# A change to a kernel

A Trainium2 kernel in Tile for eight cores. Each change is traced through the code before it is run; then its result is given, and at the end why.

## The inputs

From the reference program:

~~~python
D_MODEL = 1024
BATCH = 1
SEQ = 1024
DEPTH = 2
GRID_W = 64
CTX_LEN = 256
W_CONV = D_MODEL
W_LRU = D_MODEL
W_EVEN = W_CONV + W_LRU
N_LRU_HEADS = 8
LRU_HEAD_DIM = W_LRU // N_LRU_HEADS
CONV_WIDTH = 31
CONV_PAD = (15, 15)
SHORT_CONV_WIDTH = 4
SHORT_CONV_PAD = (2, 1)
LRU_C = 8.0
W_POOL = 2 * D_MODEL
POOL_WINDOWS = (2, 4, 8, 16)
N_POOL_GROUPS = len(POOL_WINDOWS)
POOL_GROUP_DIM = W_POOL // N_POOL_GROUPS
N_EVEN = (DEPTH + 1) // 2
N_ODD = DEPTH // 2
RMS_EPS = 1e-6
LN_EPS = 1e-5
kernel_name = "hybrid_conv_rglru_pool_prefix_dit"
_drawn_inputs = setup_float32
def setup_float32(seed: int = 0) -> dict:
    key = jax.random.key(0)
    ks = jax.random.split(key, 32)
    f32 = jnp.float32
    def nrm(k, shape, s):
        return s * jax.random.normal(k, shape, f32)
    ua = jax.random.uniform(ks[20], (N_EVEN, 2, W_LRU), f32, 0.9, 0.999)
    pa = ua ** (1.0 / LRU_C)
    lam = jnp.log(pa) - jnp.log1p(-pa)
    return {
        "x": nrm(ks[0], (BATCH, SEQ, D_MODEL), 1.0),
        "c": nrm(ks[1], (BATCH, D_MODEL), 1.0),
        "ctx": nrm(ks[2], (BATCH, CTX_LEN, D_MODEL), 1.0),
        "c_ctx": nrm(ks[3], (D_MODEL,), 1.0),
        "norm_g": 1.0 + nrm(ks[4], (DEPTH, D_MODEL), 0.1),
        "mod_w": nrm(ks[5], (DEPTH, D_MODEL, 3 * D_MODEL), 0.5 * D_MODEL ** -0.5),
        "mod_b": nrm(ks[6], (DEPTH, 3 * D_MODEL), 0.02),
        "ev_w_in": nrm(ks[7], (N_EVEN, D_MODEL, 3 * W_CONV + 2 * W_LRU), D_MODEL ** -0.5),
        "ev_conv_w": nrm(ks[8], (N_EVEN, CONV_WIDTH, W_CONV), CONV_WIDTH ** -0.5),
        "ev_conv_b": nrm(ks[9], (N_EVEN, W_CONV), 0.02),
        "ev_ln_g": 1.0 + nrm(ks[10], (N_EVEN, W_CONV), 0.1),
        "ev_ln_b": nrm(ks[11], (N_EVEN, W_CONV), 0.02),
        "ev_sconv_w": nrm(ks[12], (N_EVEN, SHORT_CONV_WIDTH, W_LRU), SHORT_CONV_WIDTH ** -0.5),
        "ev_sconv_b": nrm(ks[13], (N_EVEN, W_LRU), 0.02),
        "ev_w_r": nrm(ks[14], (N_EVEN, 2, N_LRU_HEADS, LRU_HEAD_DIM, LRU_HEAD_DIM), LRU_HEAD_DIM ** -0.5),
        "ev_b_r": nrm(ks[15], (N_EVEN, 2, W_LRU), 0.02),
        "ev_w_i": nrm(ks[16], (N_EVEN, 2, N_LRU_HEADS, LRU_HEAD_DIM, LRU_HEAD_DIM), LRU_HEAD_DIM ** -0.5),
        "ev_b_i": nrm(ks[17], (N_EVEN, 2, W_LRU), 0.02),
        "ev_lam": lam,
        "ev_w_out": nrm(ks[18], (N_EVEN, W_EVEN, D_MODEL), W_EVEN ** -0.5),
        "od_w_in": nrm(ks[21], (N_ODD, D_MODEL, 2 * W_POOL), D_MODEL ** -0.5),
        "od_w_grp": nrm(ks[22], (N_ODD, N_POOL_GROUPS, POOL_GROUP_DIM, POOL_GROUP_DIM), POOL_GROUP_DIM ** -0.5),
        "od_scale": 1.0 + nrm(ks[23], (N_ODD, W_POOL), 0.1),
        "od_w_out": nrm(ks[24], (N_ODD, W_POOL, D_MODEL), W_POOL ** -0.5),
        "final_g": 1.0 + nrm(ks[25], (D_MODEL,), 0.1),
    }
def setup_float32(seed=0):
    import zlib
    import numpy as np
    out = dict(_drawn_inputs(seed))
    spreads = {}
    factors = {'ctx': 9.584,
     'ev_conv_b': 8.0,
     'ev_ln_g': 6.256,
     'ev_ln_b': 32.485,
     'ev_b_r': 51.438,
     'ev_b_i': 25.016,
     'od_scale': 3.492}
    for name, (base, spread) in spreads.items():
        noise = np.random.default_rng([zlib.crc32(name.encode()), seed]).standard_normal(out[name].shape)
        drawn = base * np.exp(spread * noise) if base else spread * noise
        out[name] = __import__('jax').numpy.asarray(drawn.astype(out[name].dtype))
    for name, factor in factors.items():
        out[name] = (out[name] * factor).astype(out[name].dtype)
    return out
def setup_inputs():
    return {k: jnp.asarray(v).astype(jnp.bfloat16) for k, v in setup_float32(0).items()}
~~~

## The kernel

This version passes the check below.

~~~python
import numpy as np
import ml_dtypes
from concourse import mybir
import concourse.bass as bass
BF = mybir.dt.bfloat16
F = mybir.dt.float32
AF = mybir.ActivationFunctionType
OP = mybir.AluOpType
ALL = ("core_a", "core_b", "hbm")
GROUPS = [list(range(8))]
def input_shard_spec():
    return {
        "x": (None, ALL, None),
        "ctx": (None, ALL, None),
        "mod_w": (None, None, ALL),
        "mod_b": (None, ALL),
        "ev_conv_w": (None, None, ALL),
        "ev_conv_b": (None, ALL),
        "ev_sconv_w": (None, None, ALL),
        "ev_sconv_b": (None, ALL),
        "ev_w_r": (None, None, ALL, None, None),
        "ev_w_i": (None, None, ALL, None, None),
        "ev_b_r": (None, None, ALL),
        "ev_b_i": (None, None, ALL),
        "ev_lam": (None, None, ALL),
    }
def _constants():
    ident = np.zeros((128, 144), np.float32)
    ident[np.arange(128), 8 + np.arange(128)] = 1.0
    mask = np.zeros((128, 32), np.float32)
    mask[np.arange(128), np.arange(128) % 32] = 1.0
    early = np.concatenate([ident, mask], axis=1)
    pools = []
    for w in (2, 4, 8, 16):
        m = np.zeros((128, 128), np.float32)
        for t in range(128):
            r, s = divmod(t, 64)
            lo, hi = max(s - w // 2, 0), min(s + w // 2, 64)
            m[r * 64 + lo:r * 64 + hi, t] += 1.0 / (hi - lo)
            m[t, t] -= 1.0
        pools.append(m)
    late = np.concatenate(pools, axis=1)
    return early.astype(ml_dtypes.bfloat16), late.astype(ml_dtypes.bfloat16)
def kernel(tc, ins, outs):
    engines = {mybir.EngineType.PE, mybir.EngineType.Activation, mybir.EngineType.DVE,
               mybir.EngineType.Pool, mybir.EngineType.SP}
    with tc.manual_schedule(engines=engines):
        _emit(tc, ins, outs)
def _emit(tc, ins, outs):
    nc = tc.nc
    V, S, P, T, Q = nc.vector, nc.scalar, nc.gpsimd, nc.tensor, nc.sync
    out = outs[0]
    ins = {k: v[tuple(slice(None) for _ in v.shape)] for k, v in ins.items()}
    early_np, late_np = _constants()
    early_d = nc.inline_tensor(early_np, name="c_early")
    late_d = nc.inline_tensor(late_np, name="c_late")
    sb = tc.sbuf_pool(name="sb", bufs=1)
    pool = sb.__enter__()
    se = tc.sbuf_pool(name="se", bufs=1)
    cur = [se.__enter__()]
    def keep(shape, dt, name, tag=None):
        return pool.tile(shape, dt, name=name, tag=tag or name)
    def tile(shape, dt, name, tag=None):
        return cur[0].tile(shape, dt, name=name, tag=tag or name)
    DEP = mybir.DependencyInfo(mybir.DependencyClass.Sync, mybir.DependencyReason.DATA)
    def after(inst, marker):
        tc.add_manual_dep(inst.ins, marker.ins.name, DEP, reason="DMA queue order")
        return inst
    modv = [keep([128, 8, 6], F, "modv%d" % l) for l in range(2)]
    hT = tile([128, 8, 8, 128], BF, "hT")
    hcT = tile([128, 8, 256], BF, "hcT")
    ucT = keep([128, 8, 128], BF, "ucT")
    ybT = keep([128, 8, 128], BF, "ybT")
    sgaT = keep([128, 8, 128], BF, "sgaT")
    coll = tc.collective(replica_groups=GROUPS, sems=10,
                         shared_outs=[t[:] for t in (modv[0], modv[1], hT, hcT, ucT, ybT, sgaT)])
    cc = coll.__enter__()
    sems = list(cc.sems)
    def gather(dst, src, pat):
        sem = sems.pop(0)
        inc = cc.remote_dma_broadcast_einops(dst, src, remote_sem=sem, repeat=pat)
        cc.wait_inc(sem, inc, acquire=[dst])
    def alltoall(dst, src, pat):
        sem = sems.pop(0)
        inc = cc.remote_dma_broadcast_einops(dst, src, remote_sem=sem, rearrange=pat)
        cc.wait_inc(sem, inc, acquire=[dst])
    psum = tc.psum_pool(name="ps", bufs=1)
    pp = psum.__enter__()
    def bank2(name, dt=F):
        return pp.tile([128, 1024 if dt == F else 2048], dt, name=name, tag="A", bufs=2)
    def bank1(name, dt=F):
        return pp.tile([128, 512 if dt == F else 1024], dt, name=name, tag="B", bufs=4)
    rows_e = keep([16, 128], BF, "rows_e")
    rows_f = keep([22, 128], BF, "rows_f")
    cst = keep([128, 176], BF, "cst")
    ident = cst[:, 8:136]
    xt = keep([128, 1024], BF, "xt")
    mw0 = tile([128, 8, 384], BF, "mw0", "mw")
    ct = tile([32, 1024], BF, "ct")
    Q.dma_start(out=rows_e[0:8, :], in_=ins["c"].rearrange("o (k p) -> (o k) p", p=128))
    S.dma_start(out=xt[:], in_=ins["x"][0])
    Q.dma_start(out=rows_e[8:16, :], in_=ins["c_ctx"].rearrange("(k p) -> k p", p=128))
    S.dma_start(out=cst[:], in_=early_d[:, :])
    for h in range(2):
        Q.dma_start(out=mw0[:, 4 * h:4 * h + 4],
                    in_=ins["mod_w"][0, 512 * h:512 * h + 512].rearrange("(k p) c -> p k c", p=128))
    Q.dma_start(out=rows_f[0:16, :], in_=ins["norm_g"].rearrange("l (k p) -> (l k) p", p=128))
    Q.dma_start(out=rows_f[16:22, :], in_=ins["mod_b"].rearrange("l (k p) -> (l k) p", p=128))
    cwr = tile([31, 128], BF, "cwr")
    P.dma_start(out=cwr[:], in_=ins["ev_conv_w"][0])
    rows_l = keep([12, 128], BF, "rows_l")
    P.dma_start(out=rows_l[0:1, :], in_=ins["ev_conv_b"])
    P.dma_start(out=rows_l[1:5, :], in_=ins["ev_sconv_w"][0])
    P.dma_start(out=rows_l[5:6, :], in_=ins["ev_sconv_b"])
    P.dma_start(out=rows_l[6:8, :], in_=ins["ev_b_r"][0])
    P.dma_start(out=rows_l[8:10, :], in_=ins["ev_b_i"][0])
    P.dma_start(out=rows_l[10:12, :], in_=ins["ev_lam"][0])
    pid = nc.sync.partition_id()
    VA, VG, GA, XB, GB = range(5)
    win = tile([128, 5, 8, 128], BF, "win")
    def load_win(b):
        return Q.dma_start(
            out=win[:, b],
            in_=ins["ev_w_in"][0][:, bass.ds(pid * 128 + b * 1024, 128)].rearrange("(k p) c -> p k c", p=128))
    load_win(XB)
    Q.dma_start(out=ct[:], in_=ins["ctx"][0])
    eps_t = keep([128, 2], F, "eps_t")
    V.memset(eps_t[:, 0:1], 1e-6)
    V.memset(eps_t[:, 1:2], 1e-5)
    ones = keep([128, 128], BF, "ones")
    V.memset(ones[:], 1.0 / 1024)
    one1 = keep([128, 128], BF, "one1")
    V.memset(one1[:], 1.0)
    xbp = tile([128, 1028], BF, "xbp")
    xcp = tile([128, 260], BF, "xcp")
    V.memset(xbp[:, 0:2], 0.0)
    V.memset(xbp[:, 1026:1028], 0.0)
    V.memset(xcp[:, 0:2], 0.0)
    V.memset(xcp[:, 258:260], 0.0)
    Xg = tile([128, 4, 264], BF, "Xg")
    V.memset(Xg[:, :, 0:4], 0.0)
    V.memset(Xg[:, :, 260:264], 0.0)
    pe_ = bank1("ps_rows_e", BF)
    T.transpose(pe_[:, 0:16], rows_e[:], ident[0:16, 0:16])
    scv = tile([128, 8, 2], BF, "scv")
    S.activation(scv[:].rearrange("p k v -> p v k"), pe_[:, 0:16].rearrange("p (v k) -> p v k", v=2), AF.Silu)
    pf_ = bank1("ps_rows_f", BF)
    T.transpose(pf_[:, 0:22], rows_f[:], ident[0:22, 0:22])
    ve = keep([128, 22], F, "ve")
    V.tensor_copy(ve[:], pf_[:, 0:22])
    g_n = ve[:, 0:16].rearrange("p (l k) -> p l k", l=2)
    mb = ve[:, 16:22].rearrange("p (l j) -> p l j", l=2)
    def mod_mine(l, mw):
        ps = bank1("ps_mod%d" % l)
        for j in range(3):
            for k in range(8):
                T.matmul(ps[:, 2 * j:2 * j + 2], lhsT=mw[:, k, j * 128:(j + 1) * 128], rhs=scv[:, k, :],
                         start=(k == 0), stop=(k == 7))
        mine = keep([128, 6], F, "modm%d" % l)
        mk = V.tensor_tensor(out=mine[:].rearrange("p (j v) -> p j v", v=2),
                             in0=ps[:, 0:6].rearrange("p (j v) -> p j v", v=2),
                             in1=mb[:, l].unsqueeze(2).broadcast_to([128, 3, 2]), op=OP.add)
        gather(modv[l][:], mine[:], "R p f -> S p R f")
        return mk
    def mod_all(l):
        mv = modv[l][:].rearrange("p r (j v) -> p (r j) v", v=2)
        sc = keep([128, 8, 2], F, "mods%d" % l)
        V.scalar_tensor_tensor(out=sc[:], in0=mv[:, 8:16], scalar=1.0,
                               in1=g_n[:, l].unsqueeze(2).broadcast_to([128, 8, 2]), op0=OP.add, op1=OP.mult)
        return mv, sc
    def rstd_of(ssq, n, eps, name, parts=128):
        r = keep([128, 1], F, name)
        S.activation(r[0:parts], ssq, AF.Sqrt, scale=1.0 / n, bias=eps_t[0:parts, eps:eps + 1])
        V.reciprocal(r[0:parts], r[0:parts])
        return r
    junk = keep([128, 1024], BF, "junk")
    ssx = tile([128, 1], F, "ssx")
    S.activation(junk[:], xt[:], AF.Square, accum_out=ssx[:])
    rx = rstd_of(ssx[:], 1024, 0, "rx")
    xn = tile([128, 1024], BF, "xn", "t1")
    V.tensor_scalar(out=xn[:], in0=xt[:], scalar1=rx[:], scalar2=None, op0=OP.mult)
    mk = mod_mine(0, mw0)
    after(load_win(VG), mk)
    xps = bank1("xps", BF)
    for k in range(8):
        T.transpose(xps[:, k * 128:(k + 1) * 128], xn[:, k * 128:(k + 1) * 128], ident)
    junk2 = tile([32, 1024], BF, "junk2", "t0")
    ssc = tile([32, 1], F, "ssc")
    S.activation(junk2[:], ct[:], AF.Square, accum_out=ssc[:])
    rc = rstd_of(ssc[:], 1024, 0, "rc", 32)
    cn = tile([32, 1024], BF, "cn", "t2")
    V.tensor_scalar(out=cn[:], in0=ct[:], scalar1=rc[0:32], scalar2=None, op0=OP.mult)
    cps = bank1("cps", BF)
    for k in range(8):
        T.transpose(cps[:, k * 32:(k + 1) * 32], cn[:, k * 128:(k + 1) * 128], ident[0:32, 0:32])
    mv0, sc0 = mod_all(0)
    hmine = tile([128, 8, 128], BF, "hmine", "t3")
    for k in range(8):
        o = hmine[:, k].rearrange("p (i n) -> p i n", i=4)
        i_ = xps[:, k * 128:(k + 1) * 128].rearrange("p (n i) -> p i n", i=4)
        if k % 2 == 0:
            V.tensor_scalar(out=o, in0=i_, scalar1=sc0[:, k, 0:1], scalar2=mv0[:, k, 0:1], op0=OP.mult, op1=OP.add)
        else:
            mk = S.activation(o, i_, AF.Identity, scale=sc0[:, k, 0:1], bias=mv0[:, k, 0:1])
            gather(hT[:, k - 1:k + 1], hmine[:, k - 1:k + 1], "R p k f -> S p k R f")
    after(load_win(VA), mk)
    cmine = tile([128, 8, 32], BF, "cmine")
    for k in range(8):
        i_ = cps[:, k * 32:(k + 1) * 32]
        if k % 2 == 0:
            V.tensor_scalar(out=cmine[:, k], in0=i_, scalar1=sc0[:, k, 1:2], scalar2=mv0[:, k, 1:2], op0=OP.mult, op1=OP.add)
        else:
            S.activation(cmine[:, k], i_, AF.Identity, scale=sc0[:, k, 1:2], bias=mv0[:, k, 1:2])
    gather(hcT[:].rearrange("p k (r f) -> p k r f", r=8), cmine[:], "R p k f -> S p k R f")
    wri = tile([128, 2, 2, 128], BF, "wri")
    Q.dma_start(out=wri[:, 0], in_=ins["ev_w_r"][0, :, 0].rearrange("k i j -> i k j"))
    Q.dma_start(out=wri[:, 1], in_=ins["ev_w_i"][0, :, 0].rearrange("k i j -> i k j"))
    load_win(GB)
    load_win(GA)
    mw1 = tile([128, 8, 384], BF, "mw1", "mw")
    Q.dma_start(out=mw1[:], in_=ins["mod_w"][1].rearrange("(k p) c -> p k c", p=128))
    rows_m = keep([32, 128], BF, "rows_m")
    Q.dma_start(out=rows_m[0:8, :], in_=ins["ev_ln_g"].rearrange("o (k p) -> (o k) p", p=128))
    Q.dma_start(out=rows_m[8:16, :], in_=ins["ev_ln_b"].rearrange("o (k p) -> (o k) p", p=128))
    Q.dma_start(out=rows_m[16:32, :], in_=ins["od_scale"].rearrange("o (k p) -> (o k) p", p=128))
    flow = []
    def stream(dst, src):
        d = Q.dma_start(out=dst, in_=src.rearrange("(k p) c -> p k c", p=128))
        if len(flow) >= 2:
            after(d, flow[-2])
        flow.append(d)
    wout = keep([128, 16, 1024], BF, "wout")
    for q in range(8):
        stream(wout[:, 2 * q:2 * q + 2], ins["ev_w_out"][0, q * 256:(q + 1) * 256, :])
    pmat = keep([128, 4, 128], BF, "pmat")
    Q.dma_start(out=pmat[:].rearrange("p a b -> p (a b)"), in_=late_d[:, :])
    odu = keep([128, 4, 8, 512], BF, "odu")
    for g in range(4):
        for h in range(2):
            stream(odu[:, g, 4 * h:4 * h + 4], ins["od_w_in"][0, 512 * h:512 * h + 512, g * 512:(g + 1) * 512])
    fgb = keep([128, 1024], BF, "fgb")
    Q.dma_start(out=fgb[:], in_=ins["final_g"].unsqueeze(0).broadcast_to([128, 1024]))
    pl_ = bank1("ps_rows_l", BF)
    T.transpose(pl_[:, 0:12], rows_l[:], ident[0:12, 0:12])
    wps = bank1("wps")
    for g in range(4):
        for i in range(4):
            T.matmul(wps[32 * i:32 * i + 32, g * 34:(g + 1) * 34], lhsT=cwr[:, 32 * g:32 * g + 32],
                     rhs=cst[0:31, 8 + i - 3:8 + i - 3 + 34], start=True, stop=True, tile_position=(0, 32 * i))
    vl = keep([128, 12], F, "vl")
    V.tensor_copy(vl[:], pl_[:, 0:12])
    conv_b = vl[:, 0:1]
    sconv_b = vl[:, 5:6]
    sdiag = tile([128, 4, 128], BF, "sdiag")
    for k in range(4):
        V.tensor_scalar(out=sdiag[:, k], in0=ident, scalar1=vl[:, 1 + k:2 + k], scalar2=None, op0=OP.mult)
    kc = tile([128, 2], F, "kc")
    S.activation(kc[:], vl[:, 10:12], AF.Softplus, scale=-1.0)
    khalf = tile([128, 2], F, "khalf")
    V.tensor_scalar(out=khalf[:], in0=kc[:], scalar1=-4.0, scalar2=None, op0=OP.mult)
    khalfn = tile([128, 2], F, "khalfn")
    V.tensor_scalar(out=khalfn[:], in0=kc[:], scalar1=4.0, scalar2=None, op0=OP.mult)
    bhalf = tile([128, 4], F, "bhalf")
    V.tensor_scalar(out=bhalf[:], in0=vl[:, 6:10], scalar1=0.5, scalar2=None, op0=OP.mult)
    warm = keep([128, 1], F, "warm")
    S.activation(warm[:], kc[:, 0:1], AF.Tanh)
    wsh = tile([128, 4, 34], BF, "wsh")
    V.tensor_scalar(out=wsh[:].rearrange("p a b -> p (a b)"), in0=wps[:, 0:136], scalar1=0.5, scalar2=None, op0=OP.mult)
    cB = tile([128, 4, 34, 32], BF, "cB")
    def build_cB(g):
        V.tensor_tensor(out=cB[:, g], in0=cst[:, 144:176].unsqueeze(1).broadcast_to([128, 34, 32]),
                        in1=wsh[:, g].unsqueeze(2).broadcast_to([128, 34, 32]), op=OP.mult)
    build_cB(0)
    build_cB(1)
    build_cB(2)
    def hrows(k, h):
        return hT[:, k, 4 * h:4 * h + 4].rearrange("p r f -> p (r f)")
    ps_xb = bank2("ps_xb")
    pvg = [bank1("ps_vg%d" % b) for b in range(2)]
    pva = [bank1("ps_va%d" % b) for b in range(2)]
    def gated(pss, blk, k, b):
        for g in range(2):
            c0 = 32 * (2 * b + g)
            for i in range(4):
                T.matmul(pss[b][32 * i:32 * i + 32, g * 256:(g + 1) * 256].rearrange("p (r n) -> p r n", r=8),
                         lhsT=win[:, blk, k, c0:c0 + 32], rhs=hT[:, k, :, 32 * i:32 * i + 32],
                         start=(k == 0 and g == 0), stop=(k == 7), tile_position=(0, 32 * i), skip_group_check=True)
    for kp in range(4):
        for k in (2 * kp, 2 * kp + 1):
            for h in range(2):
                T.matmul(ps_xb[:, h * 512:(h + 1) * 512], lhsT=win[:, XB, k], rhs=hrows(k, h),
                         start=(k == 0), stop=(k == 7))
        if kp < 3:
            for k in (2 * kp, 2 * kp + 1):
                for b in range(2):
                    gated(pvg, VG, k, b)
    for h in range(2):
        o = xbp[:, 2 + 512 * h:2 + 512 * (h + 1)].rearrange("p (r n i) -> p r i n", r=4, i=4)
        i_ = ps_xb[:, 512 * h:512 * (h + 1)].rearrange("p (r i n) -> p r i n", r=4, i=4)
        if h == 0:
            V.tensor_copy(o, i_)
        else:
            S.copy(o, i_)
    for k in (6, 7):
        for b in range(2):
            gated(pvg, VG, k, b)
    ps_u = bank2("ps_u")
    for h in range(2):
        for k in range(4):
            T.matmul(ps_u[:, h * 512:(h + 1) * 512], lhsT=sdiag[:, k], rhs=xbp[:, k + 512 * h:k + 512 * h + 512],
                     start=(k == 0), stop=(k == 3))
    u = tile([128, 1280], BF, "u")
    V.tensor_scalar(out=u[:, 256:768], in0=ps_u[:, 0:512], scalar1=sconv_b, scalar2=None, op0=OP.add)
    S.activation(u[:, 768:1280], ps_u[:, 512:1024], AF.Identity, bias=sconv_b)
    for k in range(8):
        gated(pva, VA, k, 0)
    tr = [tile([128, 1280], F, "tr%d" % d) for d in range(2)]
    ti = [tile([128, 1280], BF, "ti%d" % d) for d in range(2)]
    a_ = [tile([128, 1280], F, "a%d" % d) for d in range(2)]
    m_ = [tile([128, 1280], F, "m%d" % d) for d in range(2)]
    rt = [tile([128, 1280], BF, "rt%d" % d) for d in range(2)]
    def gate_x(d, wi):
        px = bank2("ps_g%d%d" % (d, wi))
        for h in range(2):
            T.matmul(px[:, h * 512:(h + 1) * 512], lhsT=wri[:, wi, d],
                     rhs=u[:, 256 + h * 512:256 + (h + 1) * 512], start=True, stop=True)
        S.activation((tr, ti)[wi][d][:, 256:1280], px[:], AF.Tanh, scale=0.5,
                     bias=bhalf[:, 2 * wi + d:2 * wi + d + 1])
    def gate_c(wi):
        pc = bank1("ps_gc%d" % wi)
        for d in range(2):
            T.matmul(pc[:, d * 256:d * 256 + 256], lhsT=wri[:, wi, d], rhs=u[:, 0:256], start=True, stop=True)
        for d in range(2):
            S.activation((tr, ti)[wi][d][:, 0:256], pc[:, d * 256:d * 256 + 256], AF.Tanh, scale=0.5,
                         bias=bhalf[:, 2 * wi + d:2 * wi + d + 1])
    sg = tile([128, 1024], BF, "sg", "t6")
    def conf_gate(b):
        sl = slice(512 * b, 512 * b + 512)
        S.activation(sg[:, sl], pvg[b][:], AF.Tanh, scale=0.5)
        V.scalar_tensor_tensor(out=Xg[:, 2 * b:2 * b + 2, 4:260], in0=sg[:, sl].rearrange("p (g n) -> p g n", g=2),
                               scalar=1.0, in1=pva[b][:].rearrange("p (g n) -> p g n", g=2), op0=OP.add, op1=OP.mult)
    gate_x(0, 0)
    gate_x(1, 0)
    conf_gate(0)
    ps_xc = bank1("ps_xc")
    for k in range(8):
        T.matmul(ps_xc[:, 0:256], lhsT=win[:, XB, k], rhs=hcT[:, k], start=(k == 0), stop=(k == 7))
    V.tensor_copy(xcp[:, 2:258], ps_xc[:, 0:256])
    build_cB(3)
    gate_x(0, 1)
    gate_x(1, 1)
    ps_uc = bank1("ps_uc")
    for k in range(4):
        T.matmul(ps_uc[:, 0:256], lhsT=sdiag[:, k], rhs=xcp[:, k:k + 256], start=(k == 0), stop=(k == 3))
    V.tensor_scalar(out=u[:, 0:256], in0=ps_uc[:, 0:256], scalar1=sconv_b, scalar2=None, op0=OP.add)
    for k in range(8):
        gated(pva, VA, k, 1)
    conf_gate(1)
    gate_c(0)
    gate_c(1)
    for d in range(2):
        S.activation(a_[d][:], tr[d][:], AF.Exp, scale=khalf[:, d:d + 1], bias=khalf[:, d:d + 1])
        P.tensor_tensor(out=m_[d][:], in0=a_[d][:], in1=a_[d][:], op=OP.mult)
        S.activation(tr[d][:], tr[d][:], AF.Tanh, scale=khalfn[:, d:d + 1], bias=khalfn[:, d:d + 1])
        V.scalar_tensor_tensor(out=ti[d][:], in0=ti[d][:], scalar=1.0, in1=u[:], op0=OP.add, op1=OP.mult)
    for d in range(2):
        V.scalar_tensor_tensor(out=m_[d][:], in0=m_[d][:], scalar=1.0, in1=tr[d][:], op0=OP.add, op1=OP.mult)
        S.activation(rt[d][:], m_[d][:], AF.Sqrt, scale=0.25)
    def zblock(blk, name):
        ps = bank2("ps_" + name)
        for k in range(8):
            for h in range(2):
                T.matmul(ps[:, h * 512:(h + 1) * 512], lhsT=win[:, blk, k], rhs=hrows(k, h),
                         start=(k == 0), stop=(k == 7))
        return ps
    def zsilu(ps, name, tag):
        o = tile([128, 1024], BF, name, tag)
        for h in range(2):
            S.activation(o[:, 512 * h:512 * h + 512].rearrange("p (r n i) -> p r i n", r=4, i=4),
                         ps[:, 512 * h:512 * h + 512].rearrange("p (r i n) -> p r i n", r=4, i=4), AF.Silu)
        return o
    ps_cv = bank2("ps_cv")
    for j in range(4):
        qs = [q for q in range(-6, 7) if -3 <= 15 + 4 * q - j <= 30]
        for q in qs:
            s = 15 + 4 * q - j + 3
            for g in range(4):
                T.matmul(ps_cv[32 * g:32 * g + 32, j * 256:(j + 1) * 256], lhsT=cB[:, g, s],
                         rhs=Xg[:, g, 4 + q:4 + q + 256], start=(q == qs[0]), stop=(q == qs[-1]),
                         tile_position=(0, 32 * g))
    mod_mine(1, mw1)
    ps_gb = zblock(GB, "sgb")
    uc = tile([128, 1024], BF, "uc", "t1")
    S.activation(uc[:].rearrange("p (n j) -> p j n", j=4), ps_cv[:].rearrange("p (j n) -> p j n", j=4),
                 AF.Identity, bias=conv_b)
    alltoall(ucT[:], uc[:].rearrange("p (s f) -> p s f", s=8), "R p S f -> S p R f")
    sgb = zsilu(ps_gb, "sgb", "t2")
    ps_ga = zblock(GA, "sga")
    pm_ = bank1("ps_rows_m", BF)
    T.transpose(pm_[:, 0:32], rows_m[:], ident[0:32, 0:32])
    sga = zsilu(ps_ga, "sga", "t3")
    alltoall(sgaT[:], sga[:].rearrange("p (s f) -> p s f", s=8), "R p S f -> S p R f")
    hs = []
    for d in range(2):
        a, bx = a_[d], rt[d]
        V.tensor_tensor(out=bx[:], in0=rt[d][:], in1=ti[d][:], op=OP.mult)
        hd = tile([128, 1280], BF, "hd%d" % d, "tr%d" % d)
        if d == 0:
            V.tensor_tensor_scan(out=hd[:], data0=a[:], data1=bx[:], initial=0.0, op0=OP.mult, op1=OP.add)
        else:
            hc = tile([128, 256], F, "hc")
            V.tensor_tensor_scan(out=hc[:, ::-1], data0=a[:, 255::-1], data1=bx[:, 255::-1], initial=0.0,
                                 op0=OP.mult, op1=OP.add)
            V.tensor_tensor_scan(out=hd[:, 1279:255:-1], data0=a[:, 1279:255:-1], data1=bx[:, 1279:255:-1],
                                 initial=hc[:, 0:1], op0=OP.mult, op1=OP.add)
        hs.append(hd)
    yb = tile([128, 1024], BF, "yb", "t0")
    V.tensor_tensor(out=yb[:], in0=hs[0][:, 256:1280], in1=hs[1][:, 256:1280], op=OP.add)
    V.tensor_tensor(out=yb[:], in0=yb[:], in1=sgb[:], op=OP.mult)
    alltoall(ybT[:], yb[:].rearrange("p (s f) -> p s f", s=8), "R p S f -> S p R f")
    usq = tile([128, 8, 128], BF, "usq", "ti0")
    V.tensor_tensor(out=usq[:], in0=ucT[:], in1=ucT[:], op=OP.mult)
    ps_st = bank1("ps_st")
    for k in range(8):
        T.matmul(ps_st[:, 0:128], lhsT=ones[:], rhs=ucT[:, k], start=(k == 0), stop=(k == 7))
    for k in range(8):
        T.matmul(ps_st[:, 128:256], lhsT=ones[:], rhs=usq[:, k], start=(k == 0), stop=(k == 7))
    st = tile([128, 256], F, "st")
    V.tensor_copy(st[:], ps_st[:, 0:256])
    var = tile([128, 128], F, "var")
    V.tensor_tensor(out=var[:], in0=st[:, 0:128], in1=st[:, 0:128], op=OP.mult)
    V.tensor_tensor(out=var[:], in0=st[:, 128:256], in1=var[:], op=OP.subtract)
    V.tensor_scalar(out=var[:], in0=var[:], scalar1=0.0, scalar2=None, op0=OP.max)
    S.activation(var[:], var[:], AF.Sqrt, bias=eps_t[:, 1:2])
    un = tile([128, 8, 128], BF, "un", "ti1")
    V.tensor_tensor(out=un[:], in0=ucT[:], in1=st[:, 0:128].unsqueeze(1).broadcast_to([128, 8, 128]), op=OP.subtract)
    V.reciprocal(var[:], var[:])
    rsb = tile([128, 128], BF, "rsb")
    V.tensor_copy(rsb[:], var[:])
    vm = keep([128, 32], F, "vm")
    V.tensor_copy(vm[:], pm_[:, 0:32])
    yaT = tile([128, 8, 128], BF, "yaT")
    for h in range(2):
        ks = slice(4 * h, 4 * h + 4)
        V.tensor_tensor(out=un[:, ks], in0=un[:, ks], in1=rsb[:].unsqueeze(1).broadcast_to([128, 4, 128]), op=OP.mult)
        for k in range(4 * h, 4 * h + 4):
            V.tensor_scalar(out=un[:, k], in0=un[:, k], scalar1=vm[:, k:k + 1], scalar2=vm[:, 8 + k:9 + k],
                            op0=OP.mult, op1=OP.add)
        S.activation(yaT[:, ks], un[:, ks], AF.Silu)
    for h in range(2):
        ks = slice(4 * h, 4 * h + 4)
        V.tensor_tensor(out=yaT[:, ks], in0=yaT[:, ks], in1=sgaT[:, ks], op=OP.mult)
    def gate_rows(mv, name):
        dg = tile([128, 8, 128], BF, "dg" + name, "dg")
        for k in range(8):
            V.tensor_scalar(out=dg[:, k], in0=ident, scalar1=mv[:, 16 + k, 0:1], scalar2=None, op0=OP.mult)
        g = keep([128, 1024], BF, "gr" + name)
        for h in range(2):
            ps = bank1("ps_gr%s%d" % (name, h))
            for k in range(4):
                T.matmul(ps[:, k * 128:(k + 1) * 128], lhsT=one1[:], rhs=dg[:, 4 * h + k], start=True, stop=True)
            V.tensor_copy(g[:, 512 * h:512 * h + 512], ps[:])
        return g
    ps_o = bank2("ps_o")
    for h in range(2):
        for k in range(8):
            T.matmul(ps_o[:, h * 512:(h + 1) * 512], lhsT=ybT[:, k], rhs=wout[:, 8 + k, h * 512:(h + 1) * 512],
                     start=(k == 0), stop=False)
    mv1, sc1 = mod_all(1)
    gr0 = gate_rows(mv0, "0")
    gr1 = gate_rows(mv1, "1")
    for h in range(2):
        for k in range(8):
            T.matmul(ps_o[:, h * 512:(h + 1) * 512], lhsT=yaT[:, k], rhs=wout[:, k, h * 512:(h + 1) * 512],
                     start=False, stop=(k == 7))
    x1 = keep([128, 1024], F, "x1")
    ss1 = keep([128, 2], F, "ss1")
    def residual(ps, gr, base, dst, ss):
        for h in range(2):
            sl = slice(h * 512, (h + 1) * 512)
            V.tensor_tensor(out=dst[:, sl], in0=ps[:, sl], in1=gr[:, sl], op=OP.mult)
            V.tensor_tensor(out=dst[:, sl], in0=dst[:, sl], in1=base[:, sl], op=OP.add)
            S.activation(junk[:, sl], dst[:, sl], AF.Square, accum_out=ss[:, h:h + 1])
        V.tensor_tensor(out=ss[:, 0:1], in0=ss[:, 0:1], in1=ss[:, 1:2], op=OP.add)
    residual(ps_o, gr0, xt, x1, ss1)
    r1 = rstd_of(ss1[:, 0:1], 1024, 0, "r1")
    x1n = keep([128, 1024], BF, "x1n")
    V.tensor_scalar(out=x1n[:], in0=x1[:], scalar1=r1[:], scalar2=None, op0=OP.mult)
    h1T = keep([128, 8, 128], BF, "h1T")
    ps_h = bank1("ps_h", BF)
    for k in range(8):
        T.transpose(ps_h[:, k * 128:(k + 1) * 128], x1n[:, k * 128:(k + 1) * 128], ident)
        if k % 2 == 0:
            V.tensor_scalar(out=h1T[:, k], in0=ps_h[:, k * 128:(k + 1) * 128], scalar1=sc1[:, k, 0:1],
                            scalar2=mv1[:, k, 0:1], op0=OP.mult, op1=OP.add)
        else:
            S.activation(h1T[:, k], ps_h[:, k * 128:(k + 1) * 128], AF.Identity, scale=sc1[:, k, 0:1],
                         bias=mv1[:, k, 0:1])
    coll.__exit__(None, None, None)
    psum.__exit__(None, None, None)
    se.__exit__(None, None, None)
    sl_ = tc.sbuf_pool(name="sl", bufs=1, reuse_waits="tile")
    cur[0] = sl_.__enter__()
    odg = tile([128, 4, 8, 512], BF, "odg")
    wgrp = tile([128, 4, 4, 512], BF, "wgrp")
    odout = tile([128, 16, 1024], BF, "odout")
    def load_out(q):
        stream(odout[:, 2 * q:2 * q + 2], ins["od_w_out"][0, q * 256:(q + 1) * 256, :])
    for g in range(4):
        for h in range(2):
            stream(odg[:, g, 4 * h:4 * h + 4], ins["od_w_in"][0, 512 * h:512 * h + 512, 2048 + g * 512:2048 + (g + 1) * 512])
        stream(wgrp[:, g], ins["od_w_grp"][0, g])
        if g >= 1:
            load_out(2 * g - 2)
            load_out(2 * g - 1)
    load_out(6)
    load_out(7)
    psum2 = tc.psum_pool(name="ps2", bufs=1, reuse_waits="tile")
    pq = psum2.__enter__()
    def bk(name, dt=F):
        return pq.tile([128, 512 if dt == F else 1024], dt, name=name, tag="C", bufs=6)
    ps_f = pq.tile([128, 1024], F, name="ps_f", tag="O", bufs=1)
    def zin(h, g):
        ps = bk("ps_z%d%d" % (h, g))
        for k in range(8):
            T.matmul(ps[:], lhsT=h1T[:, k], rhs=(odu, odg)[h][:, g, k], start=(k == 0), stop=(k == 7))
        return ps
    us, dts, sgs, yts = {}, {}, {}, {}
    def st_u(g):
        ps = zin(0, g)
        us[g] = tile([128, 512], BF, "ug%d" % g)
        V.tensor_copy(us[g][:], ps[:])
    def st_pool(g):
        ps = bk("ps_d%d" % g)
        for c in range(4):
            T.matmul(ps[:, c * 128:(c + 1) * 128], lhsT=us[g][:, c * 128:(c + 1) * 128], rhs=pmat[:, g],
                     start=True, stop=True)
        dts[g] = tile([128, 4, 128], BF, "dt%d" % g)
        V.tensor_copy(dts[g][:].rearrange("p a b -> p (a b)"), ps[:])
    def st_g(g):
        ps = zin(1, g)
        sgs[g] = tile([128, 512], BF, "sg%d" % g)
        S.activation(sgs[g][:], ps[:], AF.Silu)
    def st_grp(g):
        ps = bk("ps_y%d" % g)
        for k in range(4):
            T.matmul(ps[:], lhsT=dts[g][:, k], rhs=wgrp[:, g, k], start=(k == 0), stop=(k == 3))
        y = tile([128, 512], BF, "y%d" % g)
        V.tensor_tensor(out=y[:], in0=ps[:], in1=sgs[g][:], op=OP.mult)
        pt = bk("ps_yt%d" % g, BF)
        for c in range(4):
            T.transpose(pt[:, c * 128:(c + 1) * 128], y[:, c * 128:(c + 1) * 128], ident)
        yts[g] = tile([128, 4, 128], BF, "yt%d" % g)
        for c in range(4):
            sc_ = vm[:, 16 + 4 * g + c:17 + 4 * g + c]
            if c % 2 == 0:
                V.tensor_scalar(out=yts[g][:, c], in0=pt[:, c * 128:(c + 1) * 128], scalar1=sc_, scalar2=None, op0=OP.mult)
            else:
                S.activation(yts[g][:, c], pt[:, c * 128:(c + 1) * 128], AF.Copy, scale=sc_)
    def st_out(g):
        for h in range(2):
            for c in range(4):
                T.matmul(ps_f[:, h * 512:(h + 1) * 512], lhsT=yts[g][:, c], rhs=odout[:, 4 * g + c, h * 512:(h + 1) * 512],
                         start=(g == 0 and c == 0), stop=(g == 3 and c == 3), skip_group_check=True)
    st_u(0)
    st_u(1)
    st_pool(0)
    st_g(0)
    st_u(2)
    st_pool(1)
    st_grp(0)
    st_g(1)
    st_u(3)
    st_pool(2)
    st_grp(1)
    st_out(0)
    st_g(2)
    st_pool(3)
    st_grp(2)
    st_out(1)
    st_g(3)
    st_grp(3)
    st_out(2)
    st_out(3)
    x2 = tile([128, 1024], F, "x2")
    ss2 = tile([128, 2], F, "ss2")
    residual(ps_f, gr1, x1, x2, ss2)
    r2 = rstd_of(ss2[:, 0:1], 1024, 0, "r2")
    ot = tile([128, 1024], BF, "ot")
    fin = keep([128, 8, 1024], BF, "fin", "wout")
    V.scalar_tensor_tensor(out=ot[:], in0=x2[:], scalar=r2[:], in1=fgb[:], op0=OP.mult, op1=OP.mult)
    with tc.collective(replica_groups=GROUPS, shared_outs=[fin[:]], sems=1) as cf:
        inc = cf.remote_dma_broadcast_einops(fin[:], ot[:], remote_sem=cf.sems[0], repeat="R p f -> S p R f")
        cf.wait_inc(cf.sems[0], inc, acquire=[fin[:]])
    for r in range(8):
        nc.sync.dma_start(out=out[0, r * 128:(r + 1) * 128, :], in_=fin[:, r])
    psum2.__exit__(None, None, None)
    sl_.__exit__(None, None, None)
    sb.__exit__(None, None, None)
~~~

## The check

Each version is built for the chip and then run in the instruction-level simulator with its race detector on. The run must end, and the outputs must be finite and agree with the reference within bounds. A version can fail by a data race, a semaphore race, a deadlock, NaN or inf, wrong values, a read of memory that it has not written, or a refusal by the build. The simulator fills memory that was never written with NaN and refuses most reads of bytes that still belong to an earlier tile. Tile gives a tile its slot at its first write; tiles of one tag take their slots in the order in which the code first writes them, while other ready work may be reordered; a deadlock over slots is found when the kernel is built.

## Change 1, to the kernel above

~~~diff
--- before.py
+++ after.py
@@ -2,6 +2,8 @@
 import ml_dtypes
 from concourse import mybir
 import concourse.bass as bass
+from concourse.libnrt import PhysicalAddress, logical_to_physical_core_id
+from concourse.kernels.custom_comms.operand import get_peer_info
 BF = mybir.dt.bfloat16
 F = mybir.dt.float32
 AF = mybir.ActivationFunctionType
@@ -519,6 +521,10 @@
     pq = psum2.__enter__()
     def bk(name, dt=F):
         return pq.tile([128, 512 if dt == F else 1024], dt, name=name, tag="C", bufs=6)
+    fin = keep([128, 8, 1024], BF, "fin", "wout")
+    P.memset(fin[:].rearrange("p r f -> p (r f)").bitcast(F), 0.0)
+    coll2 = tc.collective(replica_groups=GROUPS, shared_outs=[fin[:]], sems=1)
+    cf = coll2.__enter__()
     ps_f = pq.tile([128, 1024], F, name="ps_f", tag="O", bufs=1)
     def zin(h, g):
         ps = bk("ps_z%d%d" % (h, g))
@@ -587,13 +593,23 @@
     residual(ps_f, gr1, x1, x2, ss2)
     r2 = rstd_of(ss2[:, 0:1], 1024, 0, "r2")
     ot = tile([128, 1024], BF, "ot")
-    fin = keep([128, 8, 1024], BF, "fin", "wout")
     V.scalar_tensor_tensor(out=ot[:], in0=x2[:], scalar=r2[:], in1=fgb[:], op0=OP.mult, op1=OP.mult)
-    with tc.collective(replica_groups=GROUPS, shared_outs=[fin[:]], sems=1) as cf:
-        inc = cf.remote_dma_broadcast_einops(fin[:], ot[:], remote_sem=cf.sems[0], repeat="R p f -> S p R f")
-        cf.wait_inc(cf.sems[0], inc, acquire=[fin[:]])
+    def core_of(arm, r):
+        return PhysicalAddress.from_phys(
+            logical_to_physical_core_id(arm.logical - arm.logical % 8 + r, arm.node_id_4), node_id=arm.node_id_4)
+    for arm in tc.SwitchCoreId([mybir.EngineType.Pool]):
+        r = arm.logical % 8
+        if r == 0:
+            total = sum(bin(get_peer_info(core_of(arm, q), arm.pa).peer_dma_mask).count("1") for q in range(1, 8))
+            cf.wait_entry_barrier(synchronizes=[fin[:]])
+            cf.wait_inc(cf.sems[0], total, acquire=[fin[:]])
+        else:
+            peer = get_peer_info(arm.pa, core_of(arm, 0))
+            cf.remote_dma(fin[:, r], ot[:], remote_sem=cf.sems[0], pid=peer.peer_pid,
+                          routing_id=peer.peer_routing_id, dma_engine_mask=peer.peer_dma_mask)
+    coll2.__exit__(None, None, None)
     for r in range(8):
-        nc.sync.dma_start(out=out[0, r * 128:(r + 1) * 128, :], in_=fin[:, r])
+        nc.sync.dma_start(out=out[0, r * 128:(r + 1) * 128, :], in_=ot[:] if r == 0 else fin[:, r])
     psum2.__exit__(None, None, None)
     sl_.__exit__(None, None, None)
     sb.__exit__(None, None, None)
~~~

### Trace

1. The hunks in order.
 - Hunk 1 imports `PhysicalAddress`, `logical_to_physical_core_id` and `get_peer_info`. No memory is touched.
 - Hunk 2 moves `fin` (tag `"wout"`, pool `sb`) ahead of the odd layer, fills it with a Pool memset, and opens `coll2` with one semaphore there.
 - Hunk 3 removes the all-to-all-cores broadcast. A per-core switch on Pool replaces it: core 0 waits, cores 1 to 7 send `ot` to one peer.
 - The same hunk changes the source of the first output DMA from `fin[:, 0]` to `ot[:]`.

2. Space and slot. `wout` is 16*1024*2 = 32768 bytes per partition, and `fin` is 8*1024*2 = 16384. They share one slot, sized to the larger, as before. No pool grows.

3. Does the early `fin` overwrite live `wout` bytes? The first write is now `P.memset(fin[:]...)`, after `coll.__exit__`. The last reader of `wout` is `rhs=wout[:, k, h * 512:(h + 1) * 512]` in the `ps_o` accumulation, which is emitted earlier. The memset takes the slot only after the release of `wout`, so it waits for those matmuls. They wait on nothing from the new memset, so no cycle forms. Pool's earlier compute, `P.tensor_tensor(out=m_[d][:]...)`, was already needed for `ybT`.

4. Is the memset legal? The view `"p r f -> p (r f)"` has 8192 bf16 elements, which become 4096 fp32 words. The destination is SBUF, which GpSimd may write; the Trainium skill's PSUM page bars it only from PSUM. The value 0.0 has the same bytes in either dtype. All 16384 bytes are written, so no later read of `fin` meets unwritten memory, on any core.

5. Can a peer's write reach core 0's `fin` before its memset, or before `wout` is finished there? `fin` is named in `shared_outs=[fin[:]]`, and the collective is entered after the memset in program order. A peer's write is admitted by the entry barrier, which the ready signals of the collective feed. Core 0 also has `cf.wait_entry_barrier(synchronizes=[fin[:]])`. The sending arm has no explicit barrier wait, and neither did the old broadcast line. Whether `remote_dma` takes the wait itself lies in lines not printed, and this step claims no more.

6. The switch by hand, `r = arm.logical % 8`.
 - r = 0: `total` adds the set bits of `peer_dma_mask` over q = 1..7, then `cf.wait_inc(cf.sems[0], total, acquire=[fin[:]])`.
 - r = 1: one `remote_dma` of `ot` to `fin[:, 1]` with the mask from core 1 to core 0.
 - r = 4: `fin[:, 4]`, with the mask from core 4.
 - r = 7: `fin[:, 7]`, with the mask from core 7.
 
 The receiver evaluates `get_peer_info(core_of(arm, q), arm.pa)` and the sender `get_peer_info(arm.pa, core_of(arm, 0))`. For the same pair both have source first and core 0 second, so the masks agree. If each engine in the mask posts one increment, the arrivals equal `total`. The wait is for the full sum, so the partial-count danger in the Trainium skill's DMA page does not arise.

7. Could different increments satisfy the wait? `coll2` has `sems=1`, within `coll2` used by this transfer alone, and each sender issues once. Only the complete set of seven transfers reaches `total`. Cores 1 to 7 never wait on their copy, and no sender targets them.

8. Write overlap at core 0: seven senders write slices 1 to 7 of 1024 columns, all disjoint. Slice 0 keeps the memset's zeros, and nothing reads it, because `in_=ot[:] if r == 0 else fin[:, r]` substitutes `ot` there. The output DMAs read `ot` while the remote DMA also reads it: two reads, no hazard. The writer of `ot`, `V.scalar_tensor_tensor(out=ot[:]...)`, precedes both.

9. Does the long-open collective disturb the odd layer? Its instructions touch `odg`, `wgrp`, `odout` and PSUM tags `C` and `O`, none of them listed in `shared_outs`. `coll2.__exit__` comes before `psum2` and `sl_` close, so the nesting holds. The old transposes are TensorE ones, so the hang described on the Trainium skill's debugging page, a DMA crossbar transpose beside remote writes, has no party here.

10. What does each core write to `out`? The loop `for r in range(8)` stands outside the switch, so all eight cores run it.
 - Core 0: rows 0..127 from its own `ot`, rows 128..1023 from the slices received. That is the full result.
 - Core 1: rows 0..127 from core 1's `ot`, which holds sequence rows 128..255; the other 896 rows come from `fin[:, 1]` to `fin[:, 7]`, still zero from the memset.
 - Core 4: rows 0..127 hold the data of rows 512..639, the rest zero.
 - Core 7: the same with rows 896..1023 at the top.

11. Does anything restore the other cores' result? The removed line had `repeat="R p f -> S p R f"`, which put every core's block in every core's `fin`. No line replaces that for cores 1 to 7: their arm only sends. In the passing version `out` was complete on all eight cores. Now it is complete on one, and on the other seven it is finite and wrong, because the memset supplies zeros.

12. Is `out` split or compared on one core? The printed `input_shard_spec` names inputs only, and each core addresses all 1024 rows, so each has a whole copy. Which copies the comparison takes is not in the printed lines. If core 0's alone is taken, the values are right; if every core's is taken, seven disagree.

13. Weighing. Slot reuse, counts, mask direction and the memset all close. The riskiest new access for a pass is the peers' write into core 0's `fin`, closed by the entry barrier and `cf.wait_inc(cf.sems[0], total, acquire=[fin[:]])`. The strongest fault is certain on every schedule: seven cores write an output of zeros and misplaced rows. It counts only if their copies are compared. The forecast is finite wrong values, with real room for a pass if core 0's output alone is read.

Verdict before the run: it gives wrong values (chance of passing: 46 in 100).

### Result

The version passed the check.

## Why change 1 passed

A near version read memory that it had not written, or went out of bounds:

~~~text
concourse.bass_interp.WorkerFailure: Worker process crashed during simulation: 8 (exit code 1)
Worker 8 raised RuntimeError: Attempt to read data for sbuf tensor fin_1115 (id: 98) accessed memory that's potentially conflicting with
- wout_273 (line 64, id: 45)
~~~

From that version to this one:

~~~diff
--- before.py
+++ after.py
@@ -523,4 +523,5 @@
         return pq.tile([128, 512 if dt == F else 1024], dt, name=name, tag="C", bufs=6)
     fin = keep([128, 8, 1024], BF, "fin", "wout")
+    P.memset(fin[:].rearrange("p r f -> p (r f)").bitcast(F), 0.0)
     coll2 = tc.collective(replica_groups=GROUPS, shared_outs=[fin[:]], sems=1)
     cf = coll2.__enter__()
~~~

The easiest place to break is the final loop, which every core runs: `in_=ot[:] if r == 0 else fin[:, r]`. Only core 0 receives anything into `fin`. Cores 1 to 7 just send, so without a local write their `fin` bytes would still belong to `wout`, which shares the tag `"wout"`.

The near version lacks exactly `P.memset(fin[:].rearrange("p r f -> p (r f)").bitcast(F), 0.0)`. Its message reports a read of `fin_1115` conflicting with `wout_273`; the reading instruction is not named, but only these output DMAs read `fin`, and the core is likely one that receives nothing. The memset is a local first write of all 16384 bytes, so on every core `fin` takes the slot after the `wout` matmuls, before the collective is entered.

On core 0, `cf.wait_inc(cf.sems[0], total, acquire=[fin[:]])` does not itself hold an engine. The seven output DMAs that read `fin` stand after the switch and wait for the largest count over the arms, with the other arms padded, so core 0 reads all seven arrived slices.

Cores 1 to 7 write finite but incomplete outputs. That the version passes shows these copies do not count against it; that core 0's copy alone is compared is likely, but no printed line states it.

On a chip. No chip run of this version is shown, and a pass in the simulator leaves that open.

The trace in hindsight. Step 13 ranked "seven cores write an output of zeros and misplaced rows" as "certain on every schedule", though step 12 had just left open which copies are compared. What was certain was the content, not a failure. Step 13 did say that the fault counts only if those copies are compared; the forecast leaned slightly towards their being compared. The printed code pointed the other way: `in_=ot[:] if r == 0` is right on core 0 only, and the memset's zeros are read only on cores 1 to 7, so the gather looks meant for one reader.

Step 7's "Cores 1 to 7 never wait on their copy" is also wrong to the letter: the output DMAs that read `fin` stand after the join and wait for the largest count there too, though on those cores the join's padding meets it and no arrival is needed. Steps 1 and 6 treated `wait_inc` as a wait in the arm; it declares a count that later accesses of `fin` wait for.

Steps 3 and 4 were sound and named the memset as what keeps reads of `fin` legal on every core, but step 13 put the riskiest access at the peers' writes instead.

To carry over. When a broadcast to all cores becomes a gather to one, check that the cores that no longer receive still write the buffer before their shared output loop reads it. Separately establish whose output is compared before calling the other cores' stale values a failure.
